# A change to a kernel

A Trainium2 kernel in raw Bass. Each change is traced through the code before it is run; then its result is given, and at the end why.

## The inputs

From the reference program:

~~~python
D_MODEL = 1024
BATCH = 1
SEQ = 512
DEPTH = 2
GRID_W = 64
CTX_LEN = 256
HEAD_DIM = 64
RET_HEADS = 4
RET_W = RET_HEADS * HEAD_DIM
ATT_Q_HEADS = 8
ATT_KV_HEADS = 2
ATT_GROUP = ATT_Q_HEADS // ATT_KV_HEADS
ATT_W = ATT_Q_HEADS * HEAD_DIM
KV_W = ATT_KV_HEADS * HEAD_DIM
CM_GROUPS = 4
CM_CH = 64
CM_W = CM_GROUPS * CM_CH
MIX_W = RET_W + ATT_W + CM_W
IN_SPLITS = (RET_W, RET_W, RET_W, RET_W, ATT_W, KV_W, KV_W, CM_W, CM_W)
IN_W = 4 * RET_W + ATT_W + 2 * KV_W + 2 * CM_W
CHUNK = 128
WINDOW = 128
BLOCK = 128
FFN_HID = -(-8 * D_MODEL // (3 * 256)) * 256
ROPE_BASE = 10000.0
AX_PAIRS = HEAD_DIM // 4
EPS = 1e-6
kernel_name = 'hymba_style_retention_swa_gmlp_dit_trunk'
F32 = jnp.float32
_drawn_inputs = setup_inputs
def setup_inputs(seed: int = 0) -> dict:
    key = jax.random.key(seed)
    ks = jax.random.split(key, 22)
    nrm = lambda k, shape, s: jax.random.normal(k, shape, F32) * s
    base_logit = jnp.log(jnp.exp2(5.0 + jnp.arange(RET_HEADS, dtype=F32)) - 1.0)
    return {
        'x': nrm(ks[0], (BATCH, SEQ, D_MODEL), 1.0),
        'c': nrm(ks[1], (BATCH, D_MODEL), 1.0),
        'ctx': nrm(ks[2], (BATCH, CTX_LEN, D_MODEL), 1.0),
        'c_ctx': nrm(ks[3], (D_MODEL,), 1.0),
        'w_mod': nrm(ks[4], (DEPTH, D_MODEL, 6 * D_MODEL), 0.5 * D_MODEL ** -0.5),
        'b_mod': nrm(ks[5], (DEPTH, 6 * D_MODEL), 0.02),
        'norm1_g': 1.0 + nrm(ks[6], (DEPTH, D_MODEL), 0.02),
        'norm2_g': 1.0 + nrm(ks[7], (DEPTH, D_MODEL), 0.02),
        'w_in': nrm(ks[8], (DEPTH, D_MODEL, IN_W), D_MODEL ** -0.5),
        'ret_decay_f': base_logit + nrm(ks[9], (DEPTH, RET_HEADS), 0.1),
        'ret_decay_b': base_logit + nrm(ks[10], (DEPTH, RET_HEADS), 0.1),
        'ret_norm_g': 1.0 + nrm(ks[11], (DEPTH, RET_W), 0.02),
        'attn_sink': nrm(ks[12], (DEPTH, ATT_Q_HEADS), 0.5),
        'cm_norm_g': 1.0 + nrm(ks[13], (DEPTH, CM_W), 0.02),
        'cm_w_s': nrm(ks[14], (DEPTH, CM_GROUPS, CHUNK, CHUNK), CHUNK ** -0.5),
        'cm_b_s': 1.0 + nrm(ks[15], (DEPTH, CM_GROUPS, CHUNK), 0.1),
        'w_out': nrm(ks[16], (DEPTH, MIX_W, D_MODEL), MIX_W ** -0.5),
        'w_gate': nrm(ks[17], (DEPTH, D_MODEL, FFN_HID), D_MODEL ** -0.5),
        'w_up': nrm(ks[18], (DEPTH, D_MODEL, FFN_HID), D_MODEL ** -0.5),
        'w_down': nrm(ks[19], (DEPTH, FFN_HID, D_MODEL), FFN_HID ** -0.5),
        'final_norm_g': 1.0 + nrm(ks[20], (D_MODEL,), 0.02),
    }
def setup_inputs(seed=0):
    import zlib
    import numpy as np
    out = dict(_drawn_inputs(seed))
    spreads = {}
    factors = {'norm1_g': 6.922,
     'norm2_g': 6.584,
     'ret_norm_g': 8.0,
     'attn_sink': 8.0,
     'cm_norm_g': 8.0,
     'cm_b_s': 3.667,
     'final_norm_g': 2.953}
    for name, (base, spread) in spreads.items():
        noise = np.random.default_rng([zlib.crc32(name.encode()), seed]).standard_normal(out[name].shape)
        drawn = base * np.exp(spread * noise) if base else spread * noise
        out[name] = __import__('jax').numpy.asarray(drawn.astype(out[name].dtype))
    for name, factor in factors.items():
        out[name] = (out[name] * factor).astype(out[name].dtype)
    return out
~~~

## The kernel

This version passes the check below. Parts that the changes do not touch are left out, as marked.

~~~python
from contextlib import ExitStack
import concourse.bass as bass
from concourse import mybir
F32 = mybir.dt.float32
F32R = mybir.dt.float32r
ALU = mybir.AluOpType
ACT = mybir.ActivationFunctionType
AX_X = mybir.AxisListType.X
P = 128
D = 1024
KC = D // P
DEPTH = 2
SX = 512
SC = 256
NT = SX + SC
# ... lines 16 to 18 left out
FFN = 2816
FSTEPS = FFN // 256
# ... lines 21 to 23 left out
PANELS = ["rv", "rk", "akav", "rq", "cv", "cu", "aq0", "aq1", "rg"]
PANEL_COL = {"rv": C_RV, "rk": C_RK, "akav": C_AK, "rq": C_RQ, "cv": C_CV, "cu": C_CU, "rg": C_RG}
NP_IN = len(PANELS)
# ... lines 27 to 34 left out
        self.eng, self.sem, self.n, self.shift = eng, sem, 0, 0
# ... lines 36 to 45 left out
def trunk(nc, x, c, ctx_in, c_ctx, w_mod, b_mod, norm1_g, norm2_g, w_in, ret_decay_f, ret_decay_b, ret_norm_g,
          attn_sink, cm_norm_g, cm_w_s, cm_b_s, w_out, w_gate, w_up, w_down, final_norm_g, consts, out):
    stack = ExitStack()
    with stack:
# ... lines 50 to 52 left out
        def sem(name):
            if name not in sems:
                sems[name] = stack.enter_context(nc.semaphore(name))
            return sems[name]
# ... lines 57 to 63 left out
        K = sb("consts_sb", [P, K_ALL])
# ... lines 65 to 67 left out
        raw = [sb(f"raw{i}", [P, 2048]) for i in range(2)]
        wh = [sb(f"wh{i}", [P, 2, 1024], F32R) for i in range(2)]
        wl = [sb(f"wl{i}", [P, 2, 1024], F32R) for i in range(2)]
# ... lines 71 to 75 left out
        modrow = sb("modrow", [4, 512])
# ... lines 77 to 86 left out
        sel = K[0:4, K_SEL:K_SEL + 2]
# ... lines 88 to 121 left out
        ps = stack.enter_context(nc.psum_tensor("ps", [P, 8, 512], F32))
# ... lines 123 to 130 left out
        A_IN = [0, NP_IN + 4 + FSTEPS]
        A_OUT = [a + NP_IN for a in A_IN]
        A_GATE = [a + 4 for a in A_OUT]
        N_MODB = 2 * NP_IN
        B_UP = [N_MODB, N_MODB + FSTEPS]
        J_IN, J_FFN = 4, 4 + NP_IN
        block = stack.enter_context(nc.Block())
        @block.sync
        def _(sp):
            def startup_panel(q):
                dst = [raw[0], raw[1], raw_s][q % 3]
                J, half = q // 2, q % 2
                sp.dma_start(dst[:, :].rearrange("p (j n) -> p j n", j=4),
                             mod_v[0][:, 4 * half:4 * half + 4, 512 * J:512 * J + 512]).then_inc(sem(f"st_ld{q % 3}"), 16)
            sp.dma_start(crow[:, 0, :], c[0].rearrange("(p j) -> p j", j=KC)).then_inc(sem("ld_c"), 16)
            sp.dma_start(crow[:, 1, :], c_ctx.rearrange("(p j) -> p j", j=KC)).then_inc(sem("ld_c"), 16)
            sp.dma_start(K[:, :], consts).then_inc(sem("ld_k"), 16)
            sp.dma_start(xin[:, 0:4, :], x[0].rearrange("(t p) d -> p t d", p=P)).then_inc(sem("ld_x"), 16)
            for q in range(3):
                startup_panel(q)
            sp.dma_start(xin[:, 4:6, :], ctx_in[0].rearrange("(t p) d -> p t d", p=P)).then_inc(sem("ld_ctx"), 16)
            rows = 0
            for v, n in ((norm1_g.rearrange("l (k p) -> (l k) p", p=P), 16), (norm2_g.rearrange("l (k p) -> (l k) p", p=P), 16),
                         (final_norm_g.rearrange("(k p) -> k p", p=P), 8), (ret_norm_g.rearrange("l (k p) -> (l k) p", p=P), 4),
                         (cm_norm_g.rearrange("l (k p) -> (l k) p", p=P), 4)):
                sp.dma_start(rows_a[rows:rows + n, :], v).then_inc(sem("ld_small"), 16)
                rows += n
            sp.dma_start(rows_b[:, :], b_mod.rearrange("l (k p) -> (l k) p", p=P)).then_inc(sem("ld_small"), 16)
            sp.dma_start(dec[:, 0:8], ret_decay_f.rearrange("l h -> (l h)").partition_broadcast(P)).then_inc(sem("ld_small"), 16)
            sp.dma_start(dec[:, 8:16], ret_decay_b.rearrange("l h -> (l h)").partition_broadcast(P)).then_inc(sem("ld_small"), 16)
            sp.dma_start(sinkb[:, :], attn_sink.rearrange("l h -> (l h)").partition_broadcast(P)).then_inc(sem("ld_small"), 16)
            sp.dma_start(cws[:, :, :], cm_w_s.rearrange("l g p q -> p (l g) q")).then_inc(sem("ld_small"), 16)
            for l in range(DEPTH):
                for g in range(4):
                    sp.dma_start(bsb[64 * (g % 2):64 * (g % 2) + 64, l, g // 2, :],
                                 cm_b_s[l, g].partition_broadcast(64)).then_inc(sem("ld_small"), 16)
            for q in range(3, 8):
                sp.wait_ge(sem("st_hi"), q - 2)
                sp.wait_ge(sem("st_lo"), q - 2)
                startup_panel(q)
            def a_free(a, first=False):
# ... lines 172 to 179 stand in the diff
                name = PANELS[p]
                if name.startswith("aq"):
                    for h in range(2):
                        q = 2 * int(name[2]) + h
                        for part in range(2):
                            col = C_AQ + HD * (q + 4 * part)
                            at = P * h + HD * part
                            sp.dma_start(dst[:, :, at:at + HD], win_v[l][:, :, col:col + HD]).then_inc(sem(f"ld_in{l}"), 16)
                else:
                    sp.dma_start(dst, win_v[l][:, :, PANEL_COL[name]:PANEL_COL[name] + 256]).then_inc(sem(f"ld_in{l}"), 16)
            def load_modb(b):
                b_free(b, first=(b == 0))
                J, half = J_IN + b // 2, b % 2
                l, Jl = J // 12, J % 12
                sp.dma_start(raw[1][:, :].rearrange("p (j n) -> p j n", j=4),
                             mod_v[l][:, 4 * half:4 * half + 4, 512 * Jl:512 * Jl + 512]).then_inc(sem("ld_modb"), 16)
            def load_out(l, p):
                a_free(A_OUT[l] + p)
                dst = raw[0][:, :].rearrange("p (k n) -> p k n", k=KC)
                cols = slice(256 * p, 256 * p + 256)
                sp.dma_start(dst[:, 0:2, :], wout_v[l][:, 0:2, cols]).then_inc(sem(f"ld_out{l}"), 16)
                for part in range(2):
                    rows = w_out[l, 256 + 256 * part:512 + 256 * part, cols].rearrange("(k p) n -> p k n", p=HD)
                    sp.dma_start(dst[64 * part:64 * part + 64, 2:6, :], rows).then_inc(sem(f"ld_out{l}"), 16)
                sp.dma_start(dst[:, 6:8, :], wout_v[l][:, 6:8, cols]).then_inc(sem(f"ld_out{l}"), 16)
            def load_ffn(l, s):
# ... lines 206 to 212 stand in the diff
                if not first:
                    sp.wait_ge(sem(f"hiD{l}"), 2 * s)
                    sp.wait_ge(sem(f"loD{l}"), 2 * s)
                sp.dma_start(raw_d[:, :].rearrange("p (k n) -> p k n", k=2),
                             down_v[l][:, bass.ds(2 * s, 2), :]).then_inc(sem(f"ld_down{l}"), 16)
            def load_modm(s, half, first=False):
                if not first:
                    sp.wait_ge(sem("hiM"), 4 * s + 2 * half)
                    sp.wait_ge(sem("loM"), 4 * s + 2 * half)
                sp.dma_start(raw_m[:, :].rearrange("p (j n) -> p j n", j=4),
                             mod_v[1][:, 4 * half:4 * half + 4, bass.ds(512 * (s + 1), 512)]).then_inc(sem("ld_modm"), 16)
            load_in(0, 0)
            load_modb(0)
            for p in range(NP_IN):
                load_modb(2 * p + 1)
                if p + 1 < NP_IN:
                    load_in(0, p + 1)
                    load_modb(2 * p + 2)
            for l in range(DEPTH):
                if l:
                    for p in range(NP_IN):
# ... lines 234 to 237 left out
                sp.wait_ge(sem("use_a"), 2 * A_GATE[l])
# ... lines 239 to 242 left out
                with sp.Fori(1, FSTEPS) as s:
# ... lines 244 to 248 left out
            for t in range(4):
                sp.wait_ge(sem("fin_evac"), 2 * t + 2)
                sp.dma_start(out[0, P * t:P * t + P, :], otok[:, t, :]).then_inc(sem("stored"), 16)
            sp.wait_ge(sem("stored"), 64)
        @block.gpsimd
        def _(pool):
            def lo(dst, src, hi, done):
                nc.gpsimd.tensor_tensor(dst, src, hi.bitcast(F32), ALU.subtract).then_inc(sem(done), 1)
            def raw_half(buf, h):
                return buf[:, :].rearrange("p (k j n) -> p j k n", k=KC, j=2)[:, h]
            def slot_half(t, h):
                return t[:, h, :].rearrange("p (k n) -> p k n", k=KC)
            def lo_a(a, h):
                pool.wait_ge(sem("hiA"), 2 * a + h + 1)
                lo(slot_half(wl[0], h), raw_half(raw[0], h), slot_half(wh[0], h), "loA")
# ... lines 264 to 272 stand in the diff
            def lo_down(l, s):
                for h in range(2):
                    pool.wait_ge(sem(f"hiD{l}"), 2 * s + h + 1)
# ... lines 276 to 294 stand in the diff
                        lo_a(a, 0)
                        lo_a(a, 1)
                with pool.Fori(A_OUT[l] + 1, A_GATE[l] + 1) as a:
                    lo_a(a, 0)
                    lo_a(a, 1)
                lo_b(B_UP[l], 0)
                lo_b(B_UP[l], 1)
                if l == 0:
                    lo_modm(0, 0)
                    lo_modm(1, 1)
                def ffn_step(s, first=False, last=False):
                    if not first:
                        lo_down(l, s - 1)
                    for h in range(2):
                        if not (last and l):
                            lo_a(A_GATE[l] + s + 1, h)
                        if not last:
                            lo_b(B_UP[l] + s + 1, h)
# ... lines 313 to 316 left out
                with pool.Fori(1, FSTEPS - 1) as s:
                    ffn_step(s)
                ffn_step(FSTEPS - 1, last=True)
                lo_down(l, FSTEPS - 1)
        @block.scalar
        def _(act):
            ch = Chain(act, sem("act_chain"))
            def copy(dst, src):
                return nc.scalar.activation(dst, src, ACT.Copy)
# ... lines 326 to 329 left out
            def hi_a(a, h, loaded, value, first=False):
# ... lines 331 to 335 left out
                copy(slot_half(wh[0], h), raw_half(raw[0], h)).then_inc(sem("hiA"), 1)
            def hi_modb(b, h, first=False):
# ... lines 338 to 342 left out
                copy(wh[1][:, h, :], raw[1][:, 1024 * h:1024 * h + 1024]).then_inc(sem("hiB"), 1)
            def hi_b(l, s, h):
                act.wait_ge(sem(f"ld_up{l}"), 16 * (s + 1))
                act.wait_ge(sem("use_b"), 2 * (B_UP[l] + s) + h - 1)
                copy(slot_half(wh[1], h), raw_half(raw[1], h)).then_inc(sem("hiB"), 1)
# ... lines 348 to 352 left out
            def hi_down(l, s, first=False):
# ... lines 354 to 356 left out
                elif l:
                    act.wait_ge(sem("dn1_mm0"), KC * FSTEPS)
# ... lines 359 to 363 left out
            for q in range(3):
                act.wait_ge(sem(f"st_ld{q}"), 16)
                copy([wh[0], wh[1], wh_s][q][:, :, :].rearrange("p h n -> p (h n)"),
                     [raw[0], raw[1], raw_s][q][:, :]).then_inc(sem("st_hi"), 1)
            for k in range(KC):
                act.wait_ge(sem("xt_mm"), k + 1)
                copy(xT[:, k, 0:SX], ps[:, k % 2, :])
                copy(xT[:, k, SX:NT], ps[:, 2 + k % 2, 0:SC]).then_inc(sem("xt_evac"), 1)
# ... lines 372 to 374 left out
            for q in range(3, 8):
                act.wait_ge(sem(f"st_ld{q % 3}"), 16 * (q // 3 + 1))
                act.wait_ge(sem("st_use"), q - 2)
                copy([wh[0], wh[1], wh_s][q % 3][:, :, :].rearrange("p h n -> p (h n)"),
                     [raw[0], raw[1], raw_s][q % 3][:, :]).then_inc(sem("st_hi"), 1)
# ... lines 380 to 396 left out
            for l in range(DEPTH):
# ... lines 398 to 409 left out
                for p, name in enumerate(PANELS):
                    for h in range(2):
                        n = 2 * p + h
                        act.wait_ge(sem("use_a"), 2 * (a0 + p) + h + 1)
                        if p + 1 < NP_IN:
# ... lines 415 to 418 left out
                        px, pc = ps[:, h, :], ps[:, 2 + h, 0:SC]
# ... lines 420 to 439 left out
                        if l == 0 and h == 1 and p + 1 < NP_IN:
                            hi_modb(2 * p + 2, 0)
                            hi_modb(2 * p + 2, 1)
                    if p == NP_CTX - 1:
                        for v in range(3):
                            act.wait_ge(sem(f"vtr_mm{l}"), v + 1)
                            cols = slice(P * v, P * v + P)
                            copy(vtok[:, 4:6, cols], ps[:, 7, 0:SC].rearrange("p (t n) -> p t n", t=2))
                            copy(vtok[:, 0:4, cols], ps[:, 5 + v % 2, :].rearrange("p (t n) -> p t n", t=4)).then_inc(sem(f"vtr_ev{l}"), 1)
                for v in range(2):
                    act.wait_ge(sem(f"vtr_mm{l}"), 4 + v)
                    cols = slice(P * v, P * v + P)
                    if l == 0:
                        copy(cvt[:, 4:6, cols], ps[:, 7, 0:SC].rearrange("p (t n) -> p t n", t=2))
# ... lines 454 to 463 left out
                for h in range(4):
# ... lines 465 to 472 left out
                    if h % 2:
                        r = h // 2
                        act.wait_ge(sem(f"ret_pv{l}"), (r + 1) * (16 if l == 0 else 12))
                        if l == 0:
                            copy(osb[:, r, SX:NT], ps[:, 6, 0:SC])
# ... lines 478 to 488 left out
                def softmax(u):
                    i, kv = units[u]
                    wd = len(local(i)) * P + SC
# ... lines 492 to 530 left out
                def chunk(s, h, par):
                    n = 2 * s + h
                    act.wait_ge(sem("use_b"), 2 * (B_UP[l] + s) + h + 1)
                    act.wait_ge(sem(f"ev_h{l}"), n + 1)
                    nc.scalar.activation(gs[:, 0:SX], ps[:, 3 * h, :], ACT.Silu).then_inc(sem(f"gs_rdy{l}"), 1)
                    if l == 0:
                        nc.scalar.activation(gs[:, SX:NT], ps[:, 3 * h + 2, 0:SC], ACT.Silu).then_inc(sem(f"gs_rdy{l}"), 1)
                    return n
                def chunk_hi(s, h, par):
                    n = 2 * s + h
                    act.wait_ge(sem(f"ev_h{l}"), n + 2)
                    copy(hh[:, par, h, 0:W], hf[:, 0:W]).then_inc(sem(f"hh_rdy{l}"), 1)
                def ffn_step(s, par, first=False, last=False, first_down=False):
                    if not first:
                        hi_down(l, s - 1, first=first_down)
                    for h in range(2):
# ... lines 547 to 550 left out
                        elif l == 0:
# ... lines 552 to 559 left out
                with act.Fori(0, 4) as i:
                    ffn_step(2 * i + 2, 0)
                    ffn_step(2 * i + 3, 1)
                ffn_step(FSTEPS - 1, 0, last=True)
                hi_down(l, FSTEPS - 1)
            norm(4, SX)
            for t in range(4):
                for half in range(2):
                    g = 2 * t + half
                    act.wait_ge(sem("fin_mm"), g + 1)
                    copy(otok[:, t, 512 * half:512 * half + 512], ps[:, 2 + g % 2, :]).then_inc(sem("fin_evac"), 1)
        @block.vector
        def _(dve):
            ch = Chain(dve, sem("dve_chain"))
            V = nc.vector
# ... lines 575 to 586 stand in the diff
            V.tensor_tensor(c4j[:, :, 2:4], csil[:, :, :], c4j[:, :, 0:2].bitcast(F32), ALU.subtract).then_inc(sem("c4_rdy"), 1)
            def lo_start(q):
                dve.wait_ge(sem("st_hi"), q + 1)
                wl_q, wh_q, raw_q = [(wl[0], wh[0], raw[0]), (wl[1], wh[1], raw[1]), (wl_s, wh_s, raw_s)][q % 3]
                V.tensor_tensor(wl_q[:, :, :].rearrange("p h n -> p (h n)"), raw_q[:, :],
                                wh_q[:, :, :].rearrange("p h n -> p (h n)").bitcast(F32), ALU.subtract).then_inc(sem("st_lo"), 1)
            for q in range(3):
                lo_start(q)
            dve.wait_ge(sem("vc_mm"), 1)
            V.tensor_copy(vcol[:, :], ps[:, 7, 0:N_ROWS + N_BROWS]).then_inc(sem("vc_evac"), 1)
            for q in range(3, 8):
                lo_start(q)
                if q % 2 == 1:
                    if q > 3:
                        mod_add(q // 2 - 2)
# ... lines 602 to 612 left out
            ch.link(V.tensor_scalar(lt1[:, :], lt2[:, :], 2.0, None, ALU.add))
# ... lines 614 to 616 left out
            ch.link(V.tensor_scalar(lt1[:, :], lt3[:, :], 1.0 / 15, 1.0 / 13, ALU.mult, ALU.add))
            for m in (11, 9, 7, 5, 3, 1):
                ch.link(V.tensor_tensor(lt1[:, :], lt1[:, :], lt3[:, :], ALU.mult))
                ch.link(V.tensor_scalar(lt1[:, :], lt1[:, :], 1.0 / m, None, ALU.add))
# ... lines 621 to 623 left out
            ch.link(V.tensor_tensor(lg[:, :], lt3[:, :], lt1[:, :], ALU.subtract))
            ch.link(V.tensor_scalar(nlg[:, :], lg[:, :], -1.0, None, ALU.mult))
            ch.link(V.tensor_scalar(blg[:, 0:8], lg[:, 0:8], float(SX), None, ALU.mult))
            ch.link(V.tensor_scalar(blg[:, 8:16], lg[:, 8:16], float(SC), None, ALU.mult))
            def norm(u, W):
                l, second = u // 2, u % 2
                pt = [(0, SX, 0)] + ([(SX, NT, 1)] if W == NT else [])
                if u < 4:
# ... lines 632 to 634 left out
                    ch.link(V.scalar_tensor_tensor(acol[:, :, :], modcol[:, 48 * l + KC * v:48 * l + KC * v + KC, :], 1.0,
                                                   gb, ALU.add, ALU.mult))
                for k in range(KC):
                    dve.wait_ge(sem("nsq_rdy"), 8 * u + k + 1)
                    if k:
                        ins = V.tensor_tensor(nacc[:, 0:W], nacc[:, 0:W], nsq[:, k % 2, 0:W], ALU.add)
# ... lines 641 to 645 left out
                for c0, c1, s in pt:
                    last = V.tensor_scalar(nrb[:, c0:c1], ps[:, s, 0:c1 - c0], 1.0 / D, EPS, ALU.mult, ALU.add)
# ... lines 648 to 656 left out
                def lo(k):
                    dve.wait_ge(sem("zh_rdy"), 8 * u + k + 1)
                    V.tensor_tensor(zl[:, k, 0:W], nxz[:, k % 2, 0:W], zh[:, k, 0:W].bitcast(F32), ALU.subtract
                                    ).then_inc(sem("z_rdy"), 1)
                for k in range(KC):
                    if k >= 2:
                        dve.wait_ge(sem("z_rdy"), 8 * u + k - 1)
                    ch.link(V.tensor_tensor(nxz[:, k % 2, 0:W], xT[:, k, 0:W], nrb[:, 0:W], ALU.mult))
                    for c0, c1, s in pt:
                        last = V.tensor_scalar(nxz[:, k % 2, c0:c1], nxz[:, k % 2, c0:c1], acol[:, k, s:s + 1],
                                               modcol[:, sh + k, s:s + 1], ALU.mult, ALU.add)
                    last.then_inc(sem("nzf_rdy"), 1)
                    if k:
                        lo(k - 1)
                lo(KC - 1)
# ... lines 672 to 677 stand in the diff
                        if name in ("rk", "rq", "aq0", "aq1") or (name == "akav" and h == 0):
                            dst = {"rk": rk[:, h], "rq": rq[:, h], "akav": ak, "aq0": aq[:, h], "aq1": aq[:, 2 + h]}[name]
                            dve.wait_ge(sem(f"ev_in{l}"), 2 * p + h + 1)
                            src = rtmp[:, rope_n % 2, :]
                            ch.then(V.stream_shuffle(shuf[:, :], src, [(j + 16) % 32 for j in range(32)]))
                            ch.link(V.tensor_tensor(dst[:, 0:SX], src, ropeC, ALU.mult))
                            ch.link(V.tensor_tensor(shuf[:, :], shuf[:, :], ropeS, ALU.mult))
# ... lines 685 to 690 stand in the diff
                        mod_copy("use_b", 4 * p + 4)
                if l == 0:
                    mod_add(J_IN + NP_IN - 1)
                nt = W // P
                G = 4 * nt
                dve.wait_ge(sem(f"vtr_ev{l}"), 5)
                cv = cvt[:, 0:nt, :].rearrange("p t (g d) -> p (t g) d", d=HD)
                sq = cmsq[:, 0:nt, :].rearrange("p t (g d) -> p (t g) d", d=HD)
                def wide(i):
                    return cmst[:, i, 0:G].unsqueeze(2).to_broadcast([P, G, HD])
                ch.link(V.tensor_reduce(cmst[:, 0, 0:G], cv, AX_X, ALU.add))
                ch.link(V.tensor_scalar(cmst[:, 0, 0:G], cmst[:, 0, 0:G], 1.0 / HD, None, ALU.mult))
                ch.link(V.tensor_tensor(cv, cv, wide(0), ALU.subtract))
                ch.link(V.tensor_tensor(sq, cv, cv, ALU.mult))
                ch.link(V.tensor_reduce(cmst[:, 1, 0:G], sq, AX_X, ALU.add))
                V.tensor_scalar(cmst[:, 1, 0:G], cmst[:, 1, 0:G], 1.0 / HD, EPS, ALU.mult, ALU.add).then_inc(sem("cm_var"), 1)
# ... lines 707 to 711 left out
                for c0, c1, s in parts(l == 0):
                    n = c1 - c0
                    for r in range(2):
                        src = ps[:, 5 + r, :] if s == 0 else ps[:, 7, SC * r:SC * r + SC]
# ... lines 716 to 718 left out
                        ch.link(V.scalar_tensor_tensor(dst.rearrange("p (t q) -> p t q", q=P),
                                                       src.rearrange("p (t q) -> p t q", q=P), g, bias, ALU.mult, ALU.add))
                        V.tensor_tensor(dst, dst, cu[:, r, c0:c1], ALU.mult).then_inc(sem(f"cm_f{l}"), 1)
                        dve.wait_ge(sem(f"cm_hi{l}"), e + 1)
                        V.tensor_tensor(zl[:, 6 + r, c0:c1], dst, zh[:, 6 + r, c0:c1].bitcast(F32), ALU.subtract
# ... lines 724 to 731 left out
                def table_end(h):
                    b = h % 2
                    dve.wait_ge(sem(f"T_exp{l}"), h + 1)
                    ch.link(V.tensor_tensor(T[:, b, 384:512], T[:, b, 384:512], eye, ALU.add))
                    V.tensor_tensor(TC[:, b, :], TC[:, b, :], TD[:, :], ALU.add).then_inc(sem(f"T_done{l}"), 1)
# ... lines 737 to 740 left out
                for h in range(4):
# ... lines 742 to 744 left out
                    for c, s in jobs:
                        n = (SX, SC)[s]
# ... lines 747 to 757 left out
                for r in range(2):
                    dve.wait_ge(sem(f"gmean_mm{l}"), r + 1)
                    for c0, c1, s in parts(l == 0):
                        last = V.tensor_tensor(oc[:, c0:c1], osb[:, r, c0:c1], ps[:, (7, 4)[s], 0:c1 - c0], ALU.subtract)
                    last.then_inc(sem(f"oc_rdy{l}"), 1)
                    dve.wait_ge(sem(f"gvar_mm{l}"), r + 1)
                    for c0, c1, s in parts(l == 0):
                        last = V.tensor_scalar(gsq[:, c0:c1], ps[:, (7, 4)[s], 0:c1 - c0], EPS, None, ALU.add)
# ... lines 766 to 773 left out
                    V.tensor_tensor(zl[:, r, 0:W], oc[:, 0:W], zh[:, r, 0:W].bitcast(F32), ALU.subtract
# ... lines 775 to 780 left out
                def scores(u):
                    i, kv = units[u]
                    nl = P * len(local(i))
                    wd = nl + SC
# ... lines 785 to 787 left out
                    for c in range(4):
# ... lines 789 to 791 left out
                        V.tensor_tensor_reduce(s_at[:, u % 2, c, 0:wd], pair[:, SX - nl:SX + SC], K[:, mask:mask + wd], SCALE,
                                               sinkb[:, 8 * l + hd:8 * l + hd + 1], ALU.add, ALU.max,
# ... lines 794 to 796 left out
                    V.tensor_tensor(stats[:, u % 2, 8:12], sinkb[:, 8 * l + 4 * kv:8 * l + 4 * kv + 4], stats[:, u % 2, 4:8],
                                    ALU.add).then_inc(sem(f"at_nb{l}"), 1)
                def weights(u):
                    i, kv = units[u]
                    wd = P * len(local(i)) + SC
                    dve.wait_ge(sem(f"at_exp{l}"), u + 1)
                    ch.link(V.tensor_tensor(stats[:, u % 2, 16:20], stats[:, u % 2, 16:20], stats[:, u % 2, 12:16], ALU.add))
# ... lines 804 to 808 left out
                def rest(u):
                    i, kv = units[u]
                    if kv:
                        dve.wait_ge(sem(f"at_hi{l}"), u // 2 + 1)
                        q = slice(P * i, P * i + P)
                        V.tensor_tensor(zl[:, 2:6, q], ps[:, 7, :].rearrange("p (c q) -> p c q", c=4),
                                        zh[:, 2:6, q].bitcast(F32), ALU.subtract).then_inc(sem(f"at_lo{l}"), 1)
# ... lines 816 to 821 left out
                for p in range(4):
                    for h in range(2):
                        n = 2 * p + h
                        dve.wait_ge(sem("use_a"), 2 * (A_OUT[l] + p) + h + 1)
                        for c0, c1, s in parts(l == 0):
                            last = V.scalar_tensor_tensor(xT[:, n, c0:c1], ps[:, h + 2 * s, 0:c1 - c0],
                                                          modcol[:, 48 * l + 16 + n, s:s + 1], xT[:, n, c0:c1], ALU.mult, ALU.add)
# ... lines 829 to 832 left out
                V.memset(stats[:, 0, 1:2], 0.0).then_inc(sem(f"ev_h{l}"), 1)
                V.memset(stats[:, 0, 2:3], 0.0).then_inc(sem(f"ev_d{l}"), 1)
                def chunk(s, h, par):
                    n = 2 * s + h
                    per = 2 if l == 0 else 1
                    for c0, c1, sc in parts(l == 0):
                        dve.wait_ge(sem(f"gs_rdy{l}"), per * n + sc + 1)
                        up = ps[:, 3 * h + 1, :] if sc == 0 else ps[:, 3 * h + 2, SC:2 * SC]
                        last = V.tensor_tensor(hf[:, c0:c1], gs[:, c0:c1], up, ALU.mult)
                    last.then_inc(sem(f"ev_h{l}"), 1)
                    dve.wait_ge(sem(f"hh_rdy{l}"), n + 1)
                    V.tensor_tensor(hl[:, par, h, 0:W], hf[:, 0:W], hh[:, par, h, 0:W].bitcast(F32), ALU.subtract
                                    ).then_inc(sem(f"h_rdy{l}"), 1)
                    dve.wait_ge(sem(f"h_rdy{l}"), n + 1)
                def down(s):
                    dve.wait_ge(sem(f"ev_d{l}"), KC * s + 1)
# ... lines 849 to 862 stand in the diff
                        mod_copy("use_m", 4 * s + 4)
                    chunk(s, 1, par)
                    if l == 0:
                        mod_add(J_FFN + s)
                    if not first:
                        down(s - 1)
                ffn_step(0, 0, first=True)
                ffn_step(1, 1)
                with dve.Fori(0, 4) as i:
                    ffn_step(2 * i + 2, 0)
                    ffn_step(2 * i + 3, 1)
                ffn_step(FSTEPS - 1, 0)
                down(FSTEPS - 1)
                dve.wait_ge(sem(f"ev_d{l}"), KC * FSTEPS + 1)
# ... lines 877 to 888 stand in the diff
                    for w in (w_hi, w_lo):
                        last = MM(ps[:, MODBANK[0], :], c4[:, 4 * j:4 * j + P], w[:, 512 * jj:512 * jj + 512],
                                  start=(j == 0 and w is w_hi), stop=(j == 7 and w is w_lo))
                return last
# ... lines 893 to 899 stand in the diff
            pe.wait_ge(sem("ld_ctx"), 16)
            for k in range(KC):
                if k >= 2:
                    pe.wait_ge(sem("xt_evac"), k - 1)
                for t in range(6):
                    dst = ps[:, k % 2, P * t:P * t + P] if t < 4 else ps[:, 2 + k % 2, P * (t - 4):P * (t - 4) + P]
                    last = TR(dst, xin[:, t, P * k:P * k + P], eye)
                last.then_inc(sem("xt_mm"), 1)
            pe.wait_ge(sem("ld_small"), 16 * 18)
            TR(ps[:, 7, 0:N_ROWS], rows_a[:, :], eye[0:N_ROWS, 0:N_ROWS])
            TR(ps[:, 7, N_ROWS:N_ROWS + N_BROWS], rows_b[:, :], eye[0:N_BROWS, 0:N_BROWS]).then_inc(sem("vc_mm"), 1)
            for i in range(8):
                last = TR(ps[:, 5 + i // 4, P * (i % 4):P * (i % 4) + P], cws[:, i, :], eye)
            last.then_inc(sem("ws_mm"), 1)
            pe.wait_ge(sem("c4_rdy"), 1)
            pe.wait_ge(sem("vc_evac"), 1)
            for q in range(8):
                J = q // 2
                pe.wait_ge(sem("st_lo"), q + 1)
                wh_q, wl_q = [(wh[0], wl[0]), (wh[1], wl[1]), (wh_s, wl_s)][q % 3]
                if q % 2 == 0 and J:
                    mod_finish(J - 1)
                for hh_ in range(2):
                    last = mod_half(2 * (q % 2) + hh_, wh_q[:, hh_, :], wl_q[:, hh_, :])
                last.then_inc(sem("st_use"), 1)
            mod_finish(3)
            def norm(u, W):
                pe.wait_ge(sem("nacc_rdy"), 8 * u + 8)
                for c0, c1, s in ([(0, SX, 0)] + ([(SX, NT, 1)] if W == NT else [])):
                    last = MM(ps[:, s, 0:c1 - c0], ones, nacc[:, c0:c1], start=True, stop=True)
# ... lines 930 to 932 left out
            def panel_half(a, h, ctx):
                pe.wait_ge(sem("loA"), 2 * a + h + 1)
                for c0, c1, s in parts(ctx):
                    for k in range(KC):
                        w = slice(P * k, P * k + P)
                        dst = ps[:, h + 2 * s, 0:c1 - c0]
                        MM(dst, wh[0][:, h, w], zh[:, k, c0:c1], start=(k == 0), stop=False)
                        MM(dst, wh[0][:, h, w], zl[:, k, c0:c1], start=False, stop=False)
                        last = MM(dst, wl[0][:, h, w], zh[:, k, c0:c1], start=False, stop=(k == KC - 1))
                last.then_inc(sem("use_a"), 1)
            for l in range(DEPTH):
                W = NT if l == 0 else SX
                norm(2 * l, NT)
                def in_step(p, ctx, first=False):
                    for h in range(2):
                        if not first:
                            pe.wait_ge(sem(f"ev_in{l}"), 2 * p + h - 1)
                        panel_half(A_IN[l] + p, h, ctx)
                        if l == 0:
                            if h == 0 and not first:
# ... lines 953 to 959 stand in the diff
                with pe.Fori(1, NP_CTX) as p:
                    in_step(p, True)
                def to_tokens(v, slot, ctx, order):
                    pe.wait_ge(sem(f"ev_in{l}"), order)
                    if v:
                        pe.wait_ge(sem(f"vtr_ev{l}"), v)
                    if l == 0:
                        pe.wait_ge(sem("modcol_rdy"), J_IN + (NP_CTX - 1 if v < 3 else NP_IN))
                    for t in range(6 if ctx else 4):
                        dst = ps[:, 5 + (v % 3) % 2, P * t:P * t + P] if t < 4 else ps[:, 7, P * (t - 4):P * (t - 4) + P]
                        last = TR(dst, vT[:, slot, P * t:P * t + P], eye)
                    last.then_inc(sem(f"vtr_mm{l}"), 1)
                for v in range(3):
                    to_tokens(v, v, True, 6)
                pe.wait_ge(sem(f"vtr_ev{l}"), 3)
                with pe.Fori(NP_CTX, NP_IN) as p:
                    in_step(p, l == 0)
                if l == 0:
                    mod_finish(J_IN + NP_IN - 1)
# ... lines 979 to 981 left out
                for s in range(2 if l == 0 else 1):
                    for r in range(2):
                        for t in range((4, 2)[s]):
                            for g2 in range(2):
                                cols = (0, SC * r)[s] + P * t
                                last = MM(ps[64 * g2:64 * g2 + 64, (5 + r, 7)[s], cols:cols + P],
# ... lines 988 to 994 left out
                def score(j):
# ... lines 996 to 1000 left out
                    MM(ps[:, j % 3, 0:q.stop - q.start], rk[b:b + 64, r, P * c:P * c + P], rq[b:b + 64, r, q],
                       start=True, stop=True).then_inc(sem(f"ret_sc{l}"), 1)
                def value(j):
                    h, c, s = jobs[j]
                    b = 64 * (h % 2)
                    n = (SX, SC)[s]
# ... lines 1007 to 1010 left out
                    last = MM(ps[b:b + 64, 5 + s, 0:n], vtok[:, c, HD * h:HD * h + HD], Pm[:, j % 3, 0:n],
# ... lines 1012 to 1019 left out
                for r in range(2):
# ... lines 1021 to 1023 left out
                    for c0, c1, s in parts(l == 0):
                        last = MM(ps[:, (7, 4)[s], 0:c1 - c0], blk, osb[:, r, c0:c1], start=True, stop=True)
                    last.then_inc(sem(f"gmean_mm{l}"), 1)
                    pe.wait_ge(sem(f"gsq_rdy{l}"), r + 1)
                    for c0, c1, s in parts(l == 0):
                        last = MM(ps[:, (7, 4)[s], 0:c1 - c0], blk, gsq[:, c0:c1], start=True, stop=True)
# ... lines 1030 to 1035 left out
                def scores(u):
# ... lines 1037 to 1040 left out
                    for c in range(4):
# ... lines 1042 to 1044 left out
                        if loc:
                            MM(ps[:, 2 * (c % 2), SX - nl:SX], q, ak[b:b + 64, P * loc[0]:P * loc[0] + nl], start=True, stop=True)
                        MM(ps[:, 2 * (c % 2) + 1, 0:SC], q, ak[b:b + 64, SX:NT], start=True, stop=True).then_inc(sem(f"at_sc{l}"), 1)
                g = 0
                def values(u):
# ... lines 1050 to 1063 left out
                    for kk, tile in enumerate(chunks):
                        pe.wait_ge(sem(f"at_pt{l}"), g0 + kk + 1)
                        last = MM(ps[64 * kv:64 * kv + 64, 7, :], vtok[:, tile, 256 + HD * kv:256 + HD * kv + HD], pT[:, kk, :],
                                  start=(kk == 0), stop=(kk == len(chunks) - 1))
                    last.then_inc(sem(f"at_o{l}"), 1)
                for u in range(len(units)):
                    scores(u)
                    if u:
                        values(u - 1)
                values(len(units) - 1)
                pe.wait_ge(sem(f"at_lo{l}"), len(blocks))
                def out_step(p, first=False):
                    for h in range(2):
                        if not first:
                            pe.wait_ge(sem(f"ev_out{l}"), 2 * p + h - 1)
                        panel_half(A_OUT[l] + p, h, l == 0)
                out_step(0, first=True)
# ... lines 1081 to 1087 stand in the diff
                        for k in range(KC):
                            w = slice(P * k, P * k + P)
                            MM(dst, wt_h[:, h, w], zh[:, k, c0:c1], start=(k == 0), stop=False)
                            MM(dst, wt_h[:, h, w], zl[:, k, c0:c1], start=False, stop=False)
                            last = MM(dst, wt_l[:, h, w], zh[:, k, c0:c1], start=False, stop=(k == KC - 1))
                    return last
                def ffn_mod(s, h):
                    for hh_ in range(2):
                        pe.wait_ge(sem("loM"), 4 * s + 2 * h + hh_ + 1)
                        last = mod_half(2 * h + hh_, wh_m[:, hh_, :], wl_m[:, hh_, :])
                        last.then_inc(sem("use_m"), 1)
# ... lines 1099 to 1112 stand in the diff
                                last = MM(dst, wl_d[:, k, w], hh[:, par, k, c0:c1], start=False, stop=(k == 1))
# ... lines 1114 to 1119 stand in the diff
                        last = up_gate(wh[0], wl[0], h, (ps[:, 3 * h, :], ps[:, 3 * h + 2, 0:SC]))
# ... lines 1121 to 1136 stand in the diff
                ffn_step(1, 1)
                with pe.Fori(0, 4) as i:
# ... lines 1139 to 1148 stand in the diff
                for half in range(2):
                    g = 2 * t + half
                    if g >= 2:
                        pe.wait_ge(sem("fin_evac"), g - 1)
                    for i in range(4):
                        last = TR(ps[:, 2 + g % 2, P * i:P * i + P], fz[:, 4 * half + i, P * t:P * t + P], eye)
                    last.then_inc(sem("fin_mm"), 1)
_INS = ['x', 'c', 'ctx', 'c_ctx', 'w_mod', 'b_mod', 'norm1_g', 'norm2_g', 'w_in', 'ret_decay_f', 'ret_decay_b',
        'ret_norm_g', 'attn_sink', 'cm_norm_g', 'cm_w_s', 'cm_b_s', 'w_out', 'w_gate', 'w_up', 'w_down', 'final_norm_g']
def shape_constants():
    import numpy as np
    k = np.zeros((P, K_ALL), np.float32)
    k[:, K_EYE:K_EYE + P] = np.eye(P)
    k[:, K_ONES:K_ONES + P] = 1.0
    for g in range(2):
# ... lines 1164 to 1196 left out
~~~

## The check

Each version is built for the chip and then run in the instruction-level simulator with its race detector on. The run must end, and the outputs must be finite and agree with the reference within bounds. A version can fail by a data race, a semaphore race, a deadlock, NaN or inf, wrong values, a read of memory that it has not written, or a refusal by the build. The simulator fills memory that was never written with NaN and refuses most reads of bytes that still belong to an earlier tile.

## Change 1, to the kernel above

~~~diff
--- before.py
+++ after.py
@@ -172,8 +172,12 @@
                 sp.wait_ge(sem("st_hi" if first else "hiA"), 7 if first else 2 * a)
                 sp.wait_ge(sem("st_lo" if first else "loA"), 7 if first else 2 * a)
             def b_free(b, first=False):
-                sp.wait_ge(sem("st_hi" if first else "hiB"), 8 if first else 2 * b)
-                sp.wait_ge(sem("st_lo" if first else "loB"), 8 if first else 2 * b)
+                if first:
+                    sp.wait_ge(sem("st_hi"), 8)
+                    sp.wait_ge(sem("st_lo"), 8)
+                else:
+                    sp.wait_ge(sem("hiB"), 2 * b)
+                    sp.wait_ge(sem("lo_modb"), 2 * b)
             def load_in(l, p):
                 a_free(A_IN[l] + p, first=(l == 0 and p == 0))
                 dst = raw[0][:, :].rearrange("p (k n) -> p k n", k=KC)
@@ -206,7 +210,11 @@
                 a_free(A_GATE[l] + s)
                 sp.dma_start(raw[0][:, :].rearrange("p (k n) -> p k n", k=KC),
                              gate_v[l][:, :, bass.ds(256 * s, 256)]).then_inc(sem(f"ld_gate{l}"), 16)
-                b_free(B_UP[l] + s)
+                up = FSTEPS * l + s
+                if type(up) is int and up == 0:
+                    sp.wait_ge(sem("lo_modb"), 2 * N_MODB)
+                else:
+                    sp.wait_ge(sem("loB"), 2 * up)
                 sp.dma_start(raw[1][:, :].rearrange("p (k n) -> p k n", k=KC),
                              up_v[l][:, :, bass.ds(256 * s, 256)]).then_inc(sem(f"ld_up{l}"), 16)
             def load_down(l, s, first=False):
@@ -264,9 +272,6 @@
             def lo_b(b, h):
                 pool.wait_ge(sem("hiB"), 2 * b + h + 1)
                 lo(slot_half(wl[1], h), raw_half(raw[1], h), slot_half(wh[1], h), "loB")
-            def lo_modb(b, h):
-                pool.wait_ge(sem("hiB"), 2 * b + h + 1)
-                lo(wl[1][:, h, :], raw[1][:, 1024 * h:1024 * h + 1024], wh[1][:, h, :], "loB")
             def lo_modm(m, h):
                 pool.wait_ge(sem("hiM"), m + 1)
                 lo(wl_m[:, h, :], raw_m[:, 1024 * h:1024 * h + 1024], wh_m[:, h, :], "loM")
@@ -276,19 +281,9 @@
                     lo(wl_d[:, h, :], raw_d[:, 1024 * h:1024 * h + 1024], wh_d[:, h, :], f"loD{l}")
             lo_a(0, 0)
             lo_a(0, 1)
-            lo_modb(0, 0)
-            lo_modb(0, 1)
-            with pool.Fori(0, NP_IN - 1) as p:
-                lo_a(p + 1, 0)
-                lo_modb(2 * p + 1, 0)
-                lo_modb(2 * p + 1, 1)
-                lo_a(p + 1, 1)
-                lo_modb(2 * p + 2, 0)
-                lo_modb(2 * p + 2, 1)
-            lo_a(NP_IN, 0)
-            lo_modb(N_MODB - 1, 0)
-            lo_modb(N_MODB - 1, 1)
-            lo_a(NP_IN, 1)
+            with pool.Fori(1, NP_IN + 1) as a:
+                lo_a(a, 0)
+                lo_a(a, 1)
             for l in range(DEPTH):
                 if l:
                     with pool.Fori(A_IN[l] + 1, A_OUT[l] + 1) as a:
@@ -575,12 +570,12 @@
             def mod_copy(*done):
                 dve.wait_ge(sem(done[0]), done[1])
                 V.tensor_copy(modrow[:, :], ps[0:4, MODBANK[0], :]).then_inc(sem("modrow_rdy"), 1)
-            MODBANK = [4]
+            MODBANK, MODCOLS = [4], [7]
             def mod_add(J):
                 dve.wait_ge(sem("mod_fin"), J + 1)
                 b = vcol[:, bass.ds(N_ROWS + 4 * J, 4)].unsqueeze(2).to_broadcast([P, 4, 2])
                 V.tensor_tensor(modcol[:, bass.ds(4 * J, 4), :],
-                                ps[:, 7, 256:264].rearrange("p (i s) -> p i s", i=4), b, ALU.add).then_inc(sem("modcol_rdy"), 1)
+                                ps[:, MODCOLS[0], 256:264].rearrange("p (i s) -> p i s", i=4), b, ALU.add).then_inc(sem("modcol_rdy"), 1)
             ch.link(V.memset(c4[:, :].bitcast(F32), 0.0))
             dve.wait_ge(sem("csil_rdy"), 1)
             ch.link(V.tensor_copy(c4j[:, :, 0:2], csil[:, :, :]))
@@ -672,6 +667,13 @@
             for l in range(DEPTH):
                 W = NT if l == 0 else SX
                 norm(2 * l, NT)
+                def lo_modb(b):
+                    for h in range(2):
+                        dve.wait_ge(sem("hiB"), 2 * b + h + 1)
+                        V.tensor_tensor(wl[1][:, h, :], raw[1][:, 1024 * h:1024 * h + 1024], wh[1][:, h, :].bitcast(F32),
+                                        ALU.subtract).then_inc(sem("lo_modb"), 1)
+                if l == 0:
+                    lo_modb(0)
                 rope_n = 0
                 for p, name in enumerate(PANELS):
                     for h in range(2):
@@ -685,6 +687,8 @@
                             V.tensor_tensor(dst[:, 0:SX], dst[:, 0:SX], shuf[:, :], ALU.add).then_inc(sem(f"rope_done{l}"), 1)
                             rope_n += 1
                             dve.wait_ge(sem(f"rope_done{l}"), rope_n)
+                        if l == 0 and 2 * p + h + 1 < N_MODB:
+                            lo_modb(2 * p + h + 1)
                         if l == 0 and h == 0 and p:
                             mod_add(J_IN + p - 1)
                     if l == 0:
@@ -849,14 +853,14 @@
                     for n in range(KC):
                         for c0, c1, sc in parts(l == 0):
                             dve.wait_ge(sem(f"dn{sc}_mm{l}"), KC * s + n + 1)
-                            src = ps[:, 6, :] if sc == 0 else ps[:, 7, SC * (n % 2):SC * (n % 2) + SC]
+                            src = ps[:, (0, 6)[n % 2], :] if sc == 0 else ps[:, (2, 7)[n % 2], 0:SC]
                             last = V.scalar_tensor_tensor(xT[:, n, c0:c1], src, modcol[:, 48 * l + 40 + n, sc:sc + 1],
                                                           xT[:, n, c0:c1], ALU.mult, ALU.add)
                             if sc == 0:
                                 last.then_inc(sem(f"ev_d{l}"), 1)
                             else:
                                 last.then_inc(sem(f"ev_dc{l}"), 1)
-                MODBANK[0] = 6
+                MODBANK[0], MODCOLS[0] = 6, 1
                 def ffn_step(s, par, first=False):
                     chunk(s, 0, par)
                     if l == 0:
@@ -877,12 +881,12 @@
                 if l == 0:
                     dve.wait_ge(sem("ev_dc0"), KC * FSTEPS)
                 V.memset(stats[:, 0, 0:1], 0.0).then_inc(sem("x_done"), 1)
-                MODBANK[0] = 4
+                MODBANK[0], MODCOLS[0] = 4, 7
             norm(4, SX)
         @block.tensor
         def _(pe):
             MM, TR = nc.tensor.matmul, nc.tensor.transpose
-            MODBANK = [4]
+            MODBANK, MODCOLS = [4], [7]
             def mod_half(m, w_hi, w_lo):
                 for jj in range(2):
                     j = 2 * m + jj
@@ -893,7 +897,7 @@
             def mod_finish(J):
                 pe.wait_ge(sem("modrow_rdy"), J + 1)
                 for i in range(4):
-                    last = MM(ps[:, 7, 256 + 2 * i:258 + 2 * i], modrow[0:4, P * i:P * i + P], sel, start=True, stop=True)
+                    last = MM(ps[:, MODCOLS[0], 256 + 2 * i:258 + 2 * i], modrow[0:4, P * i:P * i + P], sel, start=True, stop=True)
                 last.then_inc(sem("mod_fin"), 1)
             pe.wait_ge(sem("ld_k"), 16)
             pe.wait_ge(sem("ld_x"), 16)
@@ -953,7 +957,7 @@
                                 mod_finish(J_IN + p - 1)
                             b = 2 * p + h
                             for hh_ in range(2):
-                                pe.wait_ge(sem("loB"), 2 * b + hh_ + 1)
+                                pe.wait_ge(sem("lo_modb"), 2 * b + hh_ + 1)
                                 last = mod_half(2 * h + hh_, wh[1][:, hh_, :], wl[1][:, hh_, :])
                                 last.then_inc(sem("use_b"), 1)
                 in_step(0, True, first=True)
@@ -1081,7 +1085,7 @@
                 with pe.Fori(1, 4) as p:
                     out_step(p)
                 norm(2 * l + 1, W)
-                MODBANK[0] = 6
+                MODBANK[0], MODCOLS[0] = 6, 1
                 def up_gate(wt_h, wt_l, h, banks):
                     for c0, c1, s in parts(l == 0):
                         dst = banks[s]
@@ -1099,14 +1103,15 @@
                 def down(s, par):
                     pe.wait_ge(sem(f"loD{l}"), 2 * s + 2)
                     pe.wait_ge(sem(f"h_rdy{l}"), 2 * s + 2)
+                    start = type(s) is int and s == 0
                     for n in range(KC):
                         w = slice(P * n, P * n + P)
                         for c0, c1, sc in parts(l == 0):
-                            if sc == 0:
-                                pe.wait_ge(sem(f"ev_d{l}"), KC * s + n + 1)
-                            elif n:
-                                pe.wait_ge(sem(f"ev_dc{l}"), KC * s + n)
-                            dst = ps[:, 6, :] if sc == 0 else ps[:, 7, SC * (n % 2):SC * (n % 2) + SC]
+                            if sc == 0 and not (start and n == 0):
+                                pe.wait_ge(sem(f"ev_d{l}"), KC * s + n)
+                            if sc == 1 and not (start and n < 2):
+                                pe.wait_ge(sem(f"ev_dc{l}"), KC * s + n - 1)
+                            dst = ps[:, (0, 6)[n % 2], :] if sc == 0 else ps[:, (2, 7)[n % 2], 0:SC]
                             for k in range(2):
                                 MM(dst, wh_d[:, k, w], hh[:, par, k, c0:c1], start=(k == 0), stop=False)
                                 MM(dst, wh_d[:, k, w], hl[:, par, k, c0:c1], start=False, stop=False)
@@ -1114,6 +1119,10 @@
                             last.then_inc(sem(f"dn{sc}_mm{l}"), 1)
                 def ffn_step(s, par, first=False):
                     a, b = A_GATE[l] + s, B_UP[l] + s
+                    if not (type(s) is int and s < 2):
+                        pe.wait_ge(sem(f"ev_d{l}"), KC * (s - 1))
+                        if l == 0:
+                            pe.wait_ge(sem("ev_dc0"), KC * (s - 1) - 1)
                     for h in range(2):
                         pe.wait_ge(sem("loA"), 2 * a + h + 1)
                         pe.wait_ge(sem(f"ev_h{l}"), 2 * s + h) if not first else None
@@ -1121,16 +1130,16 @@
                         last.then_inc(sem("use_a"), 1)
                         if l == 0 and h:
                             ffn_mod(s, 1)
-                        pe.wait_ge(sem("loB"), 2 * b + h + 1)
+                        pe.wait_ge(sem("loB"), 2 * (b - N_MODB) + h + 1)
                         last = up_gate(wh[1], wl[1], h, (ps[:, 3 * h + 1, :], ps[:, 3 * h + 2, SC:2 * SC]))
                         last.then_inc(sem("use_b"), 1)
                         if l == 0 and h == 0:
                             if not first:
                                 pe.wait_ge(sem("ev_d0"), KC * (s - 1) + 1)
                             ffn_mod(s, 0)
+                    pe.wait_ge(sem(f"ev_h{l}"), 2 * s + 2)
                     if l == 0:
                         mod_finish(J_FFN + s)
-                        pe.wait_ge(sem("modcol_rdy"), J_FFN + s + 1)
                     if not first:
                         down(s - 1, 1 - par)
                 ffn_step(0, 0, first=True)
@@ -1139,10 +1148,8 @@
                     ffn_step(2 * i + 2, 0)
                     ffn_step(2 * i + 3, 1)
                 ffn_step(FSTEPS - 1, 0)
-                if l == 0:
-                    pe.wait_ge(sem("ev_dc0"), KC * (FSTEPS - 1))
                 down(FSTEPS - 1, 0)
-                MODBANK[0] = 4
+                MODBANK[0], MODCOLS[0] = 4, 7
             norm(4, SX)
             pe.wait_ge(sem("fz_rdy"), 8)
             for t in range(4):
~~~

### Trace

1. Hunks in order.
   - SP `b_free` waits on `hiB`/`lo_modb`; `load_ffn` waits `lo_modb >= 2 * N_MODB`, or `loB >= 2 * up`, before filling `raw[1]`.
   - Pool loses `lo_modb`; its l=0 panel loop becomes `lo_a(a, h)` for a=1..9.
   - DVE and PE get `MODCOLS`: the modulation columns sit in bank 7 in the in-phase and bank 1 in the FFN phase.
   - DVE gains `lo_modb(b)`, writing `wl[1]` and incrementing `lo_modb`.
   - DVE and PE `down` alternate banks 0/6 (x) and 2/7 (ctx).
   - PE mod halves wait on `lo_modb`; up weights wait on `loB` rebased by `N_MODB`.
   - PE `ffn_step` gains `ev_d`/`ev_dc0` waits for s>=2 and an `ev_h >= 2s+2` wait. It loses the `modcol_rdy` wait, and the `ev_dc0` wait after the last step also goes.

2. `lo_modb` counts. `N_MODB` = 18. DVE runs b=0 after the norm, then b = 2p+h+1 while below 18, so b=0..17 once each and 36 increments. `load_ffn(0, 0)` waits for 36, which matches. Does losing `hiB` there let the DMA overwrite `raw[1]` while ACT reads it? Each low part first waits `hiB`, so 36 low parts imply 36 high parts. For l=0, s=1 the wait is `loB >= 2`; for l=1, s=0 it is 22. Pool's `lo_b` likewise follows `hiB`.

3. Rebased PE wait: l=0, s=0 gives `loB >= 1`, 2; l=1, s=10 gives b-18 = 21, so 43 and 44 of 44 Pool increments. These agree.

4. Operands of the new DVE subtraction: `raw[1]`, `wh[1]` bitcast to F32, and `wl[1]` as F32R output, all SBUF, the same form as `lo_start`. Every partition starts at 0. PE reads `wl[1]` only after `lo_modb`. Overwriting is held by `use_b`: `hiB` comes first, and `hi_b` shows a `use_b` wait. The body of `hi_modb` is left out.

5. Can DVE, in order, block this ring? At (p,h) it finishes rope and asks for `hiB` of b=2p+h+1. That high part needs the load and the consumption of b=2p+h. PE consumes b after `lo_modb(b)`, issued one half earlier. SP's `load_modb(2p+2)` needs `lo_modb(2p+1)`, issued after (p,0). `mod_copy("use_b", 4*p+4)` comes after `lo_modb(2p+2)`, and PE needs that copy only at (p+1,0). The printed lines show no cycle; the exact place of the odd high parts on ACT is left out.

6. Pool panels: previously `lo_a(0)`, p+1 = 1..8, and `lo_a(9)`; now 0, then 1..9. The following loop starts at `A_OUT[l] + 1` = 10. Nothing is skipped.

7. PE `down(0)`, run inside `ffn_step(1, 1)`. n=0 writes banks 0 and 2 with no `ev_d` wait, but `ev_h >= 4` was just taken. `ev_h` starts at 1 from the memset, and chunk (1,0) raises it to 4 after DVE has read banks 1 and 2, itself after ACT's `gs_rdy` reads of 0 and 2. n=1 writes bank 6: `mod_finish` waited `modrow_rdy`, so the row copy has left it. n=2 waits `ev_d >= 2`, meaning n=0 is evacuated, and `ev_dc0 >= 1`. The recycling distance is right.

8. A middle trip, s=4. The entry wait `ev_d >= 24` means down(2) through n=6, since 1+16+7 = 24; `ev_dc0 >= 23` says the same for ctx. Banks 0 and 2 are then free for the gate. Bank 6 still holds n=7, and `ffn_mod(4, 0)` waits `ev_d0 >= 25`. Bank 7's n=7 is protected in down(3), n=1, by `ev_dc0 >= 24`.

9. The last `down(10)`: n=0 needs `ev_d >= 80` and `ev_dc0 >= 79`, the n=6 evacuations of down(9). n=1 needs 81 and 80. The removed final `ev_dc0` wait is therefore covered.

10. Deadlock by the new entry waits? DVE runs down(s-2) in its step s-1, and PE has issued all of it in its own step s-1. Chunk (s,0), which `ev_h >= 2s+2` names, needs only `use_b` from (s,0) and ACT's Silu. Neither depends on a later PE instruction.

11. Now bank 1 and the removed `modcol_rdy` wait. At l=0 PE writes the columns with `MM(ps[:, MODCOLS[0], 256 + 2 * i:258 + 2 * i], ...)`. DVE reads them in `mod_add(J_FFN + s)`, from `ps[:, MODCOLS[0], 256:264]`. The next PE write of bank 1 is the h=0 up product, `up_gate(wh[1], wl[1], h, (ps[:, 3 * h + 1, :], ...))`, covering columns 0..511. What now orders read before write?

12. For s>=2, take PE entering step 2. It waits `ev_d1`-style counts on l=0, namely `ev_d0 >= 8`. DVE issues `mod_add(J_FFN + 1)` before its down(0), and ScalarE/VectorE queues are strict FIFO in the Trainium skill's PSUM page. The n=6 increment therefore lies behind the earlier read. From step 2 on the removed wait has a substitute.

13. Step 0 into step 1. `if not (type(s) is int and s < 2)` is false for the plain integer 1, so there is no entry wait. PE has issued `mod_finish(13)` in step 0, with no down since `first`. Step 1 then takes `loA`, `ev_h >= 2` (chunk (0,0)), the gate product, and `loB >= 3`, and writes bank 1.

14. DVE in step 0: chunk(0,0), `mod_copy("use_m", 4)`, chunk(0,1), then `mod_add(13)`. `ev_h >= 2` is raised before chunk(0,1), hence before that read. Even chunk(0,1)'s `ev_h` or `h_rdy` would precede it.

15. Could `loB >= 3` or `loA` carry the order indirectly? `loB` comes from Pool after `hiB`, which comes from ACT on load and `use_b`. `loA` is Pool after `hiA`. The only DVE increment after `mod_add(13)` and before DVE needs step 1's products is `modcol_rdy`: step 0 skips `down`, and chunk(1,0) needs the very up product in question. The only wait for that count next to it was the deleted `pe.wait_ge(sem("modcol_rdy"), J_FFN + s + 1)`. Some ACT FFN lines are left out, but the printed chain has no such wait.

16. So DVE's read of bank 1, columns 256..263, and PE's write of the same bytes are unordered. The PSUM page of the Trainium skill also calls simultaneous TensorE write and VectorE read of one bank × quadrant a collision. The gate matmuls give the read time in practice, so values may well survive, but time is not an order. Layer 1 has no modulation and does not repeat it.

17. Weighing: counts, recycling of banks 0/2/6/7 and the move of the low parts to DVE close on printed lines. The one open place is bank 1 between `mod_add(J_FFN)` and step 1's first up product, unordered on every schedule. The forecast is a data race reported there, in layer 0.

Verdict before the run: it fails with a data race (chance of passing: 10 in 100).

### Result

The version failed with a data race.

~~~text
PsumBankConflict: PSUM bank conflict (core 0): PE WRITE(ps) and the earlier DVE READ(ps) both use PSUM bank 1, partitions 0-31, and nothing orders them: the earlier instruction is DVE instruction #533 and engine PE is only synchronized with DVE instructions through #529.
Prior Instruction I-3128 : DVE TensorTensor wait:S[mod_fin]>=14 out=[dt.float32@modcol_set+104:[[192, 128], [1, 8]]] in=[dt.float32@ps_set+768:[[4096, 128], [1, 8]], dt.float32@vcol_set+100:[[144, 128], [1, 4], [0, 2]]] op=AluOpType.add  update:S[modcol_rdy]++1
Current Instruction I-6083 :  PE Matmult wait:S[loB]>=3 out=[dt.float32@ps_set+512:[[4096, 128], [1, 512]]] in=[dt.float32r@zh_set:[[6144, 128], [1, 512]], dt.float32r@wh1_set:[[2048, 128], [1, 128]]] start_tensor_calc=True stop_tensor_calc=False tile_size=(128, 128) tile_position=(0, 0) 
~~~

## Trying a fix

Steps 13 to 16 found this: PE's `loB>=3` matmul is step 1's first up product, and DVE #533, waiting `mod_fin>=14`, is `mod_add(13)`; PE knows DVE through #529. Waiting just before the bank 1 write supplies the order and keeps `down` free of the deleted stall.

~~~diff
--- before.py
+++ after.py
@@ -1131,4 +1131,6 @@
                         if l == 0 and h:
                             ffn_mod(s, 1)
+                        if l == 0 and h == 0 and not first:
+                            pe.wait_ge(sem("modcol_rdy"), J_FFN + s)
                         pe.wait_ge(sem("loB"), 2 * (b - N_MODB) + h + 1)
                         last = up_gate(wh[1], wl[1], h, (ps[:, 3 * h + 1, :], ps[:, 3 * h + 2, SC:2 * SC]))
~~~

`mod_add(J_FFN + s - 1)` raises `modcol_rdy` to `J_FFN + s`, so step 1 waits for 14, exactly the read reported. PE already issued the matching `mod_finish` one step earlier, so no cycle arises, and the next increment follows a later `mod_finish`. Bank recycling in `down` agrees on the printed lines. The remaining risk is an order on left-out ACT or DVE lines that the first race hid. Chance of passing: 85 in 100.

The patched version passed the check.

The run confirms the placement: the check finds no fault in the whole version, so the remaining risk named in the forecast did not show; it was not run on a chip. The patch cures the fault. From step 2 on the new wait repeats an order that the `ev_d` entry wait already gives, so only step 1 needs it. The change stays whole, and `down(s - 1)` still need not wait for `mod_add(J_FFN + s)`. No other printed place needs mending.

## Why change 1 failed

The deciding rule is the message's and the Trainium skill's PSUM page: a TensorE write and a VectorE read of one bank × quadrant must be ordered. That page says overlapping accesses raise `PSUM_COLLISION` and return wrong data, so on a chip the run would end with that error and the read could come back wrong if they overlap; whether they do was not run. Before the change the columns lay in bank 7, and the deleted wait held PE before `down` reused it.

The trace in hindsight. The forecast of the trace was right. Steps 13 to 15 decided it, and they hold.

Recounting 36, 44, 24/23, 80/79 and 81/80 agrees with the code.

Step 5 rests partly on left-out ACT lines, as does step 4 for `hi_modb`; the patched version, which keeps those lines, settles that the check finds no fault there. Step 16's remark that the gate matmuls "give the read time in practice" is a guess, not run. Step 12's substitute from step 2 on agrees with the printed order of DVE but was not tested alone, since the patched version waits in every layer 0 step after the first.

To carry over. When a PSUM result is moved to another bank and the wait for its reader is dropped, find the next access to the new bank by an engine other than the reader, here a TensorE write, and check the order in every peeled trip, especially those that a test such as `s < 2` exempts from the replacement wait.
